# A change to a kernel

A Trainium2 kernel in raw Bass. Each change is traced through the code before it is run; then its result is given, and at the end why.

## The inputs

From the reference program:

~~~python
D_MODEL = 1024
BATCH = 1
SEQ = 1024
DEPTH = 1
D_MIX = D_MODEL
RWKV_HEAD = 64
RWKV_HEADS = 8
RWKV_WIDTH = RWKV_HEADS * RWKV_HEAD
DECAY_LORA = 64
ICLR_LORA = 64
GATE_LORA = 128
MLA_HEADS = 8
MLA_NOPE = 64
MLA_ROPE = 32
MLA_V = 64
MLA_WIDTH = MLA_HEADS * MLA_V
Q_LORA = 384
KV_LORA = 256
ROPE_BASE = 10000.0
ATTN_BLOCK = 128
D_FF = 4 * D_MODEL
ALPHA = (2 * DEPTH) ** 0.25
BETA = (8 * DEPTH) ** -0.25
LN_EPS = 1e-5
RMS_EPS = 1e-6
GN_EPS = 64e-5
RWKV_SPLITS = [RWKV_WIDTH, RWKV_WIDTH, RWKV_WIDTH, DECAY_LORA, ICLR_LORA, GATE_LORA]
MLA_SPLITS = [Q_LORA, KV_LORA, MLA_ROPE]
RWKV_COLS = sum(RWKV_SPLITS)
MLA_COLS = sum(MLA_SPLITS)
IN_COLS = RWKV_COLS + MLA_COLS
kernel_name = "hymba_rwkv7_mla_deepnorm_layer"
_drawn_inputs = setup_inputs
def setup_inputs(seed: int = 0) -> dict:
    key = jax.random.key(seed)
    ks = jax.random.split(key, 26)
    f32 = jnp.float32
    nrm = lambda k, shape, s: jax.random.normal(k, shape, f32) * s
    L = DEPTH
    x = jax.random.normal(ks[0], (BATCH, SEQ, D_MODEL), f32)
    offset = jax.random.randint(ks[1], (BATCH, 1), 0, 4096, dtype=jnp.int32)
    positions = (offset + jnp.arange(SEQ, dtype=jnp.int32)[None, :]).astype(jnp.int32)
    return {
        "x": x,
        "positions": positions,
        "w_in": nrm(ks[2], (L, D_MODEL, IN_COLS), D_MODEL ** -0.5),
        "shift_mu": jax.random.uniform(ks[3], (L, RWKV_COLS), f32),
        "decay_w0": jax.random.uniform(ks[4], (L, RWKV_WIDTH), f32, -5.0, 1.0),
        "decay_w2": nrm(ks[5], (L, DECAY_LORA, RWKV_WIDTH), 0.1),
        "iclr_a0": nrm(ks[6], (L, RWKV_WIDTH), 0.5),
        "iclr_a2": nrm(ks[7], (L, ICLR_LORA, RWKV_WIDTH), 0.1),
        "gate_g2": nrm(ks[8], (L, GATE_LORA, RWKV_WIDTH), GATE_LORA ** -0.5),
        "k_k": 0.85 + nrm(ks[9], (L, RWKV_WIDTH), 0.05),
        "k_a": 1.0 + nrm(ks[10], (L, RWKV_WIDTH), 0.05),
        "r_k": nrm(ks[11], (L, RWKV_HEADS, RWKV_HEAD), 0.1),
        "lnx_g": 1.0 + nrm(ks[12], (L, RWKV_WIDTH), 0.1),
        "lnx_b": nrm(ks[13], (L, RWKV_WIDTH), 0.01),
        "q_norm_g": 1.0 + nrm(ks[14], (L, Q_LORA), 0.1),
        "w_uq": nrm(ks[15], (L, Q_LORA, MLA_HEADS * (MLA_NOPE + MLA_ROPE)), Q_LORA ** -0.5),
        "kv_norm_g": 1.0 + nrm(ks[16], (L, KV_LORA), 0.1),
        "w_ukv": nrm(ks[17], (L, KV_LORA, MLA_HEADS * (MLA_NOPE + MLA_V)), KV_LORA ** -0.5),
        "w_out": nrm(ks[18], (L, D_MIX, D_MODEL), BETA * D_MIX ** -0.5),
        "ln1_g": 1.0 + nrm(ks[19], (L, D_MODEL), 0.1),
        "ln1_b": nrm(ks[20], (L, D_MODEL), 0.01),
        "w_ffn1": nrm(ks[21], (L, D_MODEL, D_FF), D_MODEL ** -0.5),
        "w_ffn2": nrm(ks[22], (L, D_FF, D_MODEL), BETA * D_FF ** -0.5),
        "ln2_g": 1.0 + nrm(ks[23], (L, D_MODEL), 0.1),
        "ln2_b": nrm(ks[24], (L, D_MODEL), 0.01),
    }
def setup_inputs(seed=0):
    import zlib
    import numpy as np
    out = dict(_drawn_inputs(seed))
    spreads = {}
    factors = {'decay_w2': 5.632,
     'k_k': 61.592,
     'k_a': 17.667,
     'lnx_g': 8.275,
     'lnx_b': 64.0,
     'q_norm_g': 8.0,
     'kv_norm_g': 7.917,
     'ln1_b': 5.671,
     'ln2_b': 5.711}
    for name, (base, spread) in spreads.items():
        noise = np.random.default_rng([zlib.crc32(name.encode()), seed]).standard_normal(out[name].shape)
        drawn = base * np.exp(spread * noise) if base else spread * noise
        out[name] = __import__('jax').numpy.asarray(drawn.astype(out[name].dtype))
    for name, factor in factors.items():
        out[name] = (out[name] * factor).astype(out[name].dtype)
    return out
~~~

## The kernel

This version passes the check below. Parts that the changes do not touch are left out, as marked.

~~~python
from contextlib import ExitStack
import numpy as np
import concourse.bass as bass
from concourse import mybir
ALU = mybir.AluOpType
ACT = mybir.ActivationFunctionType
F32 = mybir.dt.float32
F32R = mybir.dt.float32r
I32 = mybir.dt.int32
AX_X = mybir.AxisListType.X
P = 128
D = 1024
S = 1024
KT = D // P
TT = S // P
HALF = 512
# ... lines 17 to 20 left out
RT = RW // P
# ... lines 22 to 28 left out
CH = 64
NC_ = S // CH
EXP_M05 = float(np.exp(-0.5))
SCALE = float((HD + ROPE) ** -0.5)
# ... lines 33 to 36 left out
C_KK = C_A0 + RT
# ... lines 38 to 50 left out
class Steps:
    def __init__(self, sem):
        self.sem, self.base, self.n = sem, 0, 0
    def on(self, eng):
        self.eng, self.base, self.n = eng, self.base + self.n, 0
        return self
    def mark(self, ins):
        ins.then_inc(self.sem, 1)
        self.n += 1
        return self.n
    def wait(self, n=None):
        self.eng.wait_ge(self.sem, self.base + (self.n if n is None else n))
# ... lines 63 to 71 left out
    def at(self, name, kb, shape, dtype=F32):
        return self.nc.alloc_sbuf_tensor_at(name, shape, dtype, offset=BASE + int(kb * KB))
def sems(nc, ctx, *names):
    return [ctx.enter_context(nc.semaphore(n)) for n in names]
# ... lines 76 to 96 left out
        last = nc.tensor.matmul(out[:, c, tt, :], square[:, tt * P:(tt + 1) * P], ones_block[:, 0:P:HD],
                                start=True, stop=True)
    return last
def project_in(nc, mem, k, x, w_in, positions):
# ... lines 101 to 127 left out
    with ExitStack() as ctx:
        consts_in, cols_in, xT_ready, xhi_done, xlo_done, keep_done = sems(
# ... lines 130 to 143 left out
        def _(sp):
# ... lines 145 to 153 left out
            sp.dma_start(pos[:], positions.to_broadcast([P, S])).then_inc(pos_in, 16)
# ... lines 155 to 206 left out
        def _(act):
# ... lines 208 to 212 left out
            act.wait_ge(keep_done, 1)
            def pair(i, trip):
                for j in range(2):
                    act.wait_ge(slab_mm[j], trip + 1)
                    nc.scalar.activation(hT[:, 2 * i + j, :], ps[:, 2 * j:2 * j + 2, :].rearrange("p b n -> p (b n)"),
                                         ACT.Identity, scale=keep[:, bass.ds(2 * i + j, 1)]).then_inc(h_scaled[j], 1)
# ... lines 219 to 233 left out
            for n, (_, _, _, width) in enumerate(LATENTS):
                act.wait_ge(sum_mm, n + 1)
                act.wait_ge(init, 2)
                nc.scalar.activation(root[n][:], ps[:, 4 + 2 * n:6 + 2 * n, :].rearrange("p b n -> p (b n)"), ACT.Sqrt,
                                     scale=1.0 / width, bias=rms_eps[:]).then_inc(rooted, 1)
# ... lines 239 to 243 left out
            for c in range(RT):
                nc.scalar.activation(key_square[c][:], hT[:, T_K + c, :], ACT.Square,
                                     scale=cols[:, C_KK + c:C_KK + c + 1]).then_inc(keys_squared, 1)
# ... lines 247 to 252 left out
        def _(dve):
# ... lines 254 to 259 left out
            def mix(j, i, trip):
                dve.wait_ge(h_scaled[j], trip + 1)
                flat = ps[:, 2 * j:2 * j + 2, :].rearrange("p b n -> p (b n)")
                nc.vector.scalar_tensor_tensor(hT[:, 2 * i + j, 1:S], flat[:, 0:S - 1],
                                               cols[:, bass.ds(C_MU + 2 * i + j, 1)], hT[:, 2 * i + j, 1:S],
                                               ALU.mult, ALU.add).then_inc(h_mixed[j], 1)
# ... lines 266 to 269 left out
            def angles():
# ... lines 271 to 274 left out
                step.wait()
                step.mark(V.tensor_scalar(a, a, col(C_FREQ), None, ALU.mult))
                step.wait()
                step.mark(V.tensor_scalar(u, a, 1.0 / PI2, MAGIC, ALU.mult, ALU.add))
                step.wait()
                step.mark(V.tensor_scalar(u, u, MAGIC, None, ALU.subtract))
                for c in (C1, C2, C3):
                    step.wait()
                    step.mark(V.scalar_tensor_tensor(a, u, -c, a, ALU.mult, ALU.add))
                step.wait()
                step.mark(V.tensor_scalar(a, a, PI_BELOW, -PI_BELOW, ALU.min, ALU.max))
                step.wait()
                step.mark(V.scalar_tensor_tensor(turns[pe32, :], trig[pe32, :], -1.0, trig[pe32, :], ALU.mult, ALU.max))
                step.wait()
                V.tensor_scalar(trig[pe32, :], turns[pe32, :], -1.0, float(np.pi / 2), ALU.mult, ALU.add)\
                    .then_inc(sin_in, 1)
            def add_squares():
                for j in range(2):
                    dve.wait_ge(h_mixed[j], early)
                for n, (_, tiles, _, _) in enumerate(LATENTS):
                    dve.wait_ge(squared, n + 1)
                    for c in range(1, tiles):
                        if c > 1:
                            step.wait()
# ... lines 299 to 302 left out
            def rotate_key():
# ... lines 304 to 306 left out
                step.wait()
                step.mark(V.tensor_tensor(key_rot[pe32, :], hT[pe32, T_PE, :], trig[pe32, :], ALU.mult))
                step.mark(V.tensor_tensor(turns[pe32, :], hT[sw32, T_PE, :], trig[sw32, :], ALU.mult))
                step.wait()
                V.tensor_tensor(key_rot[pe32, :], key_rot[pe32, :], turns[pe32, :], ALU.add).then_inc(rotated, 1)
# ... lines 312 to 327 left out
            nc.vector.tensor_scalar(keep[:], cols[:, C_MU:C_MU + SLABS], -1.0, 1.0, ALU.mult, ALU.add)\
                .then_inc(keep_done, 1)
# ... lines 330 to 332 left out
            for a, b, extra in ((0, 1, angles), (1, 2, rotate_key), (2, 4, lambda: invert(0)),
                                (4, 5, lambda: (step.wait(), normalise(0), invert(1))),
                                (5, 6, lambda: (step.wait(), normalise(1)))):
# ... lines 336 to 340 left out
            step.wait()
# ... lines 342 to 344 left out
def mla(nc, mem, k, t):
    hT, cols, ident, ps = k.hT, k.cols, k.ident, k.ps
    ym_hi, ym_lo = k.ym_hi, k.ym_lo
# ... lines 348 to 369 left out
    T = ((2, 3), (4, 5))
# ... lines 371 to 376 stand in the diff
    TAKES += [(qt, (0, 1) if qt >= TT // 2 else ((TT - 1 - qt) % 2,)) for qt in S_ORDER] + [("m", (0, 1))]
# ... lines 378 to 382 left out
        return sum(b in banks for _, banks in TAKES[:names.index(what)])
# ... lines 384 to 390 stand in the diff
            "b_m_ready")
# ... lines 392 to 399 left out
        def _(sp):
            def load(h, p):
                sp.dma_start(w_uq[p][:], t["w_uq"][h]).then_inc(w_in[p], 16)
                sp.dma_start(w_ukv[p][:], t["w_ukv"][h]).then_inc(w_in[p], 16)
# ... lines 404 to 409 stand in the diff
                    load(2 * i + p, p)
        @block.tensor
        def _(pe):
# ... lines 413 to 425 left out
            def k_item(h, p):
                pe.wait_ge(q_pe_done, h + 1)
# ... lines 428 to 442 left out
            def s_item(h, p, qt):
# ... lines 444 to 446 left out
                for n, b in enumerate(BANKS[qt]):
                    take(h, qt, b)
                    keys = slice(n * HALF, min((n + 1) * HALF, (qt + 1) * P))
# ... lines 450 to 464 left out
            def st(h, p, kt):
# ... lines 466 to 470 left out
                for b in range(2):
# ... lines 472 to 476 left out
                    keys = slice(kt * P, (kt + 1) * P)
# ... lines 478 to 533 left out
        def _(act):
            def front(h, p, n):
                if n == 0:
                    for b in range(2):
                        act.wait_ge(item[b], USES[b] * h + nth("q", b) + 1)
                    nc.scalar.activation(q_hi[p][lo64, :], flat(A, lo64), ACT.Copy).then_inc(q_hi_done, 1)
                    if not (type(h) is int and h == 0):
                        act.wait_ge(q_ready, h)
                    nc.scalar.activation(q_pe[hi64, :], flat(A, hi64), ACT.Copy).then_inc(q_pe_done, 1)
                if n == 1:
                    for b in range(2):
                        act.wait_ge(item[b], USES[b] * h + nth("k", b) + 1)
                    nc.scalar.activation(k_hi[p][lo64, :], flat(A, lo64), ACT.Copy).then_inc(k_hi_done, 1)
# ... lines 547 to 553 left out
            def sweep(h, p, more):
                for kt in range(TT):
                    act.wait_ge(st_ready, TT * h + kt + 1)
                    act.wait_ge(pv_done, TT * h + kt - 2 + PROBS_FREE)
                    nc.scalar.activation(probs[kt % 3][:, kt * P:S], flat(T[kt % 2])[:, kt * P:S], ACT.Exp,
                                         scale=SCALE).then_inc(exp_done, 1)
# ... lines 560 to 569 left out
                nc.scalar.activation(att[:], flat(O), ACT.Copy).then_inc(o_read, 1)
# ... lines 571 to 577 left out
            sweep(NH - 1, 1, False)
        @block.vector
# ... lines 580 to 585 stand in the diff
            for p in range(2):
                last = V.tensor_tensor(k_lo[p][pe32, :], k.key_rot[pe32, :], k_hi[p][pe32, :].bitcast(F32), ALU.subtract)
# ... lines 588 to 596 left out
            def front_q(h, p, first=False):
                dve.wait_ge(q_hi_done, h + 1)
                low_part(q_lo[p], q_hi[p])
                dve.wait_ge(q_pe_done, h + 1)
# ... lines 601 to 609 left out
            def maxima(h, p):
                for qt in S_ORDER:
                    for n, b in enumerate(BANKS[qt]):
# ... lines 613 to 618 left out
                step.wait()
# ... lines 620 to 627 left out
            def leave(h, p):
                step.wait()
# ... lines 630 to 633 left out
            step.wait()
# ... lines 635 to 654 left out
        def _(pool):
            step = k.pool_steps.on(pool)
            G = nc.gpsimd
            def rotate(h, p):
                pool.wait_ge(rot_ready, 2 * h + 2)
                step.mark(G.tensor_tensor(q_hi[p][pe32, :], rot_a[pe32, :], rot_b[pe32, :], ALU.add))
                step.mark(G.tensor_tensor(rot_a[pe32, :], rot_a[pe32, :], rot_b[pe32, :], ALU.add))
                step.wait()
                G.tensor_tensor(q_lo[p][pe32, :], rot_a[pe32, :], q_hi[p][pe32, :].bitcast(F32), ALU.subtract)\
                    .then_inc(q_ready, 1)
            def store(h, p, i):
                rows = slice(64 * p, 64 * p + 64)
                pool.wait_ge(y_ready, h + 1 + ATT_FREE)
                step.mark(G.tensor_tensor(ym_hi[rows, i, :], y_full[rows, :], ones[rows, 0:1].to_broadcast([64, S]),
                                          ALU.mult))
                step.wait()
                G.tensor_tensor(ym_lo[rows, i, :], y_full[rows, :], ym_hi[rows, i, :].bitcast(F32), ALU.subtract)\
# ... lines 672 to 680 left out
            step.wait()
# ... lines 682 to 687 left out
            with pool.Fori(0, NH // 2 - 1) as i:
                step.enter(i, 6)
                for p in range(2):
# ... lines 691 to 696 stand in the diff
    step.mark(V.reciprocal(k.att_recip[0:HD, :], k.att[rows, :]))
    step.wait()
    step.mark(V.tensor_tensor(k.att_y[rows, :], k.att[0:HD, :], k.att_recip[0:HD, :], ALU.mult))
    step.wait()
    step.mark(V.tensor_copy(k.ym_hi[rows, tile, :], k.att_y[rows, :]))
    step.wait()
    step.mark(V.tensor_tensor(k.ym_lo[rows, tile, :], k.att_y[rows, :], k.ym_hi[rows, tile, :].bitcast(F32), ALU.subtract))
def widened(stats, wide, c):
    src = stats[:, c, :, :].rearrange("p t h -> p (t h)").rearrange("p (a o) -> p a o", o=1)
    return wide[:].rearrange("p (a d) -> p a d", d=HD), src.to_broadcast([P, 2 * TT, HD])
def spread_stats(nc, outs, wide, ident):
    for tt in range(TT):
        at = tt % 4 * P
        last = nc.tensor.matmul(outs[tt // 4][:, at:at + P], wide[:, tt * P:(tt + 1) * P], ident[:], start=True, stop=True)
    return last
SB = 16
def matrices(x):
    return x.rearrange("(c m p r j) -> c m p r j", c=RT, m=NC_, p=2, j=CH)[:, :, :, 0:CH, :]
def rwkv_inputs(nc, mem, k, t):
# ... lines 716 to 718 left out
    logw = [mem.at(f"logw{j}", 102 + 4 * j, [P, S]) for j in range(2)]
    rate = [mem.at(f"rate{j}", 110 + 4 * j, [P, S]) for j in range(RT)]
# ... lines 721 to 734 stand in the diff
    spare = mem.at("spare", 4.75, [P, 1])
    k.own_merge = mem.at("own_merge", 153, [P, 12, CH], I32)
    k.eye = mem.at("eye", 156, [P, CH])
    beta, cum, kk = k.beta, k.cum, k.kk
    flat = lambda b: ps[:, b:b + 2, :].rearrange("p b n -> p (b n)")
    SPREAD = (6, 4)
    with ExitStack() as ctx:
# ... lines 742 to 767 stand in the diff
            sp.dma_start(k.gate[:], t["gate_g2"]).then_inc(later_in, 16)
            sp.dma_start(k.chunk_mask[:], t["chunk_mask"]).then_inc(later_in, 16)
            for p in range(2):
# ... lines 771 to 803 stand in the diff
        def _(pe):
            def lora(c):
                for n, (done, free) in enumerate(((z_mm, logw_done), (a_mm, rate_done))):
# ... lines 807 to 811 left out
                    last.then_inc(done, 1)
# ... lines 813 to 822 stand in the diff
            pe.wait_ge(tanh_done, 1)
            lora(0)
# ... lines 825 to 839 stand in the diff
            for c in range(RT):
                act.wait_ge(z_mm, c + 1)
                if c >= 2:
                    act.wait_ge(cum_done, c - 1)
                nc.scalar.activation(logw[c % 2][:], flat(0), ACT.Sigmoid, bias=cols[:, C_W0 + c:C_W0 + c + 1])\
                    .then_inc(logw_done, 1)
                act.wait_ge(a_mm, c + 1)
                nc.scalar.activation(beta[:, c, :], flat(2), ACT.Sigmoid, bias=cols[:, C_A0 + c:C_A0 + c + 1])\
                    .then_inc(rate_done, 1)
                act.wait_ge(rate_done, c + 1)
                act.wait_ge(keep_done, 1)
                nc.scalar.activation(rate[c][:], beta[:, c, :], ACT.Identity, scale=cols[:, C_KA + c:C_KA + c + 1],
                                     bias=keep_a[:, c:c + 1]).then_inc(key_rate, 1)
# ... lines 853 to 870 stand in the diff
            V.tensor_scalar(keep_a[:], cols[:, C_KA:C_KA + RT], -1.0, 1.0, ALU.mult, ALU.add).then_inc(keep_done, 1)
            out, src = widened(norm, wide[0], 0)
            V.tensor_copy(out, src).then_inc(wide_done, 1)
# ... lines 874 to 881 stand in the diff
                dve.wait_ge(key_rate, c + 1)
                dve.wait_ge(spread, c + 1)
                V.scalar_tensor_tensor(kk[:, c, :], hT[:, T_K + c, :], cols[:, C_KK + c:C_KK + c + 1],
                                       flat(SPREAD[c % 2]), ALU.mult, ALU.mult).then_inc(kk_done, 1)
                dve.wait_ge(kk_done, c + 1)
                V.scalar_tensor_tensor(beta[:, c, :], beta[:, c, :], -1.0, kk[:, c, :], ALU.mult, ALU.mult)\
                    .then_inc(beta_done, 1)
            def decay_keys(c):
# ... lines 890 to 910 stand in the diff
            decay_sum(2)
# ... lines 912 to 929 stand in the diff
                pool.wait_ge(key_rate, c + 1)
                pool.wait_ge(kk_done, c + 1)
                nc.gpsimd.tensor_tensor(hT[:, T_K + c, :], hT[:, T_K + c, :], rate[c][:], ALU.mult)\
                    .then_inc(blend_done, 1)
            def widen(c):
                pool.wait_ge(wide_done, c)
                if c >= 2:
                    pool.wait_ge(spread, c - 1)
                out, src = widened(norm, wide[c % 2], c)
                nc.gpsimd.tensor_copy(out, src).then_inc(wide_done, 1)
            def undecay_beta(c):
# ... lines 941 to 965 stand in the diff
    at = [94.0]
    def new(name, shape, dtype=F32, copies=1):
        out = []
        size = -(-int(np.prod(shape[1:])) * 4 // 32) * 32 / KB
        for n in range(copies):
            out.append(mem.at(f"{name}{n}", at[0], shape, dtype))
            at[0] += size
        return out if copies > 1 else out[0]
    tile = [P, RT, CH]
    decay = new("decay", tile, copies=3)
    undecay = new("undecay", tile, copies=2)
    kd = new("k_undecayed", tile, copies=2)
    rd = new("r_decayed", tile, copies=3)
    ks = new("k_scores", [P, RT, 2, CH], copies=2)
# ... lines 980 to 983 left out
    bk_tok = new("bk_tok", [P, 2, RT, CH], copies=2)
# ... lines 985 to 992 left out
    own = (slice(0, 64), slice(64, P))
# ... lines 994 to 996 left out
    cols = lambda c: slice(c * CH, (c + 1) * CH)
    view = lambda bank, n=RT, at=0: ps[:, bank, at * CH:(at + n) * CH].rearrange("p (c n) -> p c n", n=CH)
    now = lambda m: slice(m * CH, (m + 1) * CH)
    with ExitStack() as ctx:
# ... lines 1001 to 1019 left out
        def _(pe):
# ... lines 1021 to 1069 left out
            def scores_step(m):
                q, a = m % 2, m % 3
                pe.wait_ge(kd_ready, m + 1)
                pe.wait_ge(rd_ready, m + 1)
                if m >= 1:
                    pe.wait_ge(sc_ready, m)
                for c in range(RT):
                    for p in range(2):
                        mm(ps[own[p], B_KS, cols(2 * c + A_)], kd[q][own[p], c, :], kk_all[own[p], c, now(m)],
                           start=True, stop=True)
                    for p in range(2):
                        mm(ps[own[p], B_KS, cols(2 * c + R)], kd[q][own[p], c, :], rd[a][own[p], c, :],
                           start=True, stop=True)
                    for p in range(2):
                        last = mm(ps[own[p], B_B, cols(c)], beta[own[p], c, now(m)], rd[a][own[p], c, :],
                                  start=True, stop=True)
                last.then_inc(scores_mm, 1)
            def transposes(m):
                q = m % 2
                if m >= 1:
                    pe.wait_ge(tok_ready, m)
                for c in range(RT):
                    for p in range(2):
                        mm(ps[own[p], B_BKT, cols(B * RT + c)], beta[own[p], c, now(m)], k.eye[own[p], :],
                           start=True, stop=True)
                    for p in range(2):
                        mm(ps[own[p], B_BKT, cols(K * RT + c)], kd[q][own[p], c, :], k.eye[own[p], :],
                           start=True, stop=True)
                    for p in range(2):
                        last = mm(ps[own[p], B_V, cols(c)], hT[own[p], T_V + c, now(m)], k.eye[own[p], :],
                                  start=True, stop=True)
                last.then_inc(tr_done, 1)
            def product(bank, lhsT, rhs_of, at=0):
                for c in range(RT):
                    for p in range(2):
                        last = mm(ps[own[p], bank, cols(at + c)], lhsT[own[p], c, :], rhs_of[own[p], c, :],
                                  start=True, stop=True)
                return last
            def stage(m, chain, ahead):
                n, z = m - 1, m % 3
                if ahead:
# ... lines 1111 to 1114 left out
                if ahead:
# ... lines 1116 to 1122 left out
                if ahead:
# ... lines 1124 to 1127 left out
                if ahead:
                    pe.wait_ge(t1_out, LEVELS * m + 2)
                    pe.wait_ge(xt_up, LEVELS * m + 1)
# ... lines 1131 to 1139 stand in the diff
        def _(act):
            A = nc.scalar.activation
            def exp_step(m):
# ... lines 1143 to 1146 left out
                A(decay[m % 3][:], cum[:, :, now(m)], ACT.Exp, scale=-EXP_M05)
                A(undecay[m % 2][:], cum[:, :, now(m)], ACT.Exp, scale=EXP_M05).then_inc(exps, 1)
# ... lines 1149 to 1161 left out
            def tokens_step(m):
                act.wait_ge(tr_done, m + 1)
                if m >= 2:
                    act.wait_ge(y_mm, m - 1)
                A(v_tok[m % 2][:], view(B_V), ACT.Copy).then_inc(v_ready, 1)
# ... lines 1167 to 1172 stand in the diff
                if m < NC_ - 1:
                    exp_step(m + 1)
                if m:
                    u_step(m - 1)
                if m < NC_:
# ... lines 1178 to 1184 stand in the diff
            V = nc.vector
            step = k.dve_steps.on(dve)
            def r_step(m):
# ... lines 1188 to 1190 left out
                V.tensor_tensor(rd[m % 3][:], hT[:, T_R:T_R + RT, now(m)], decay[m % 3][:], ALU.mult)\
# ... lines 1192 to 1197 left out
            def state_out(n):
                dve.wait_ge(s_mm, n + 1)
                step.mark(V.tensor_tensor(state_sum[:], state[n % 2][:], view(B_SA), ALU.add))
                step.wait()
                if n >= 1:
                    dve.wait_ge(y_mm, n)
                V.tensor_tensor(state[1 - n % 2][:], state_sum[:],
                                decay[n % 3][:, :, CH - 1:CH].to_broadcast([P, RT, CH]), ALU.mult)\
                    .then_inc(state_ready, 1)
            def merged(x, l, transposed):
                m01 = merge[:, 2 * l + transposed:2 * l + transposed + 1, :].to_broadcast([P, RT, CH])
                return V.copy_predicated(x[:], m01, view(B_X, at=transposed * XT0))
            def mask_step(m):
                q = m % 2
                dve.wait_ge(scores_mm, m + 1)
                if m >= 2:
                    dve.wait_ge(y_mm, m - 1)
                both = mask[:].rearrange("p (o n) -> p o n", o=1).to_broadcast([P, RT, P])
                until = mask[:, CH:P].rearrange("p (o n) -> p o n", o=1).to_broadcast([P, RT, CH])
                V.tensor_tensor(ks[q][:].rearrange("p c a t -> p c (a t)"),
                                ps[:, B_KS, :].rearrange("p (c n) -> p c n", n=P), both, ALU.mult)
# ... lines 1219 to 1224 stand in the diff
                if m < NC_:
                    dve.wait_ge(xt_mm, LEVELS * m + 1)
# ... lines 1227 to 1229 left out
                    state_out(m - 1)
                if m < NC_:
# ... lines 1232 to 1237 stand in the diff
        @block.gpsimd
        def _(pool):
            G = nc.gpsimd
            for m in range(NC_):
# ... lines 1242 to 1245 left out
                G.tensor_tensor(kd[m % 2][:], hT[:, T_K:T_K + RT, now(m)], undecay[m % 2][:], ALU.mult)\
                    .then_inc(kd_ready, 1)
def rwkv_outputs(nc, mem, k, t):
# ... lines 1249 to 1252 left out
    scale = mem.at("gn_scale", 158, [P, RT, TT, 2])
    gn_eps = mem.at("gn_eps", 4.5, [P, 1])
    flat = lambda b: ps[:, b:b + 2, :].rearrange("p b n -> p (b n)")
    MEAN, DOT, VAR = 0, 2, 4
    SPREAD, GATE = (0, 2), (4, 6)
    var = ps[:, VAR, 0:RT * TT * 2].rearrange("p (c t h) -> p c t h", c=RT, t=TT)
    with ExitStack() as ctx:
        init, mean_mm, dot_in, dot_mm, gate_mm, dev, bonus, sq_done, var_mm = sems(
            nc, ctx, "e_init", "e_mean_mm", "e_dot_in", "e_dot_mm", "e_gate_mm", "e_dev", "e_bonus", "e_sq", "e_var_mm")
        root_done, scaled, spread, done, hi_done, lo_done, wide_done, w_out_in = sems(
# ... lines 1263 to 1265 left out
        def _(sp):
            for kt, raw in enumerate(k.wout_raw):
# ... lines 1268 to 1270 left out
        def _(pe):
# ... lines 1272 to 1289 left out
            for c in range(RT):
# ... lines 1291 to 1300 left out
                spread_stats(nc, [ps[:, b, :], ps[:, b + 1, :]], square[c % 2], ident).then_inc(spread, 1)
        @block.scalar
        def _(act):
# ... lines 1304 to 1310 left out
            nc.scalar.activation(scale[:], var, ACT.Sqrt, scale=1.0 / HD, bias=gn_eps[:]).then_inc(root_done, 1)
            act.wait_ge(scaled, 1)
            for c in range(RT + 1):
                if c < RT:
                    if c >= 2:
                        act.wait_ge(spread, c - 1)
# ... lines 1317 to 1322 left out
        def _(dve):
# ... lines 1324 to 1330 left out
            for c in range(RT):
                dve.wait_ge(mean_mm, c + 1)
                V.scalar_tensor_tensor(y[:, c, :], flat(MEAN), -1.0 / HD, y[:, c, :], ALU.mult, ALU.add).then_inc(dev, 1)
# ... lines 1334 to 1336 left out
                V.tensor_tensor(dot[c][:], flat(DOT), hT[:, T_V + c, :], ALU.mult).then_inc(bonus, 1)
            dve.wait_ge(root_done, 1)
            V.reciprocal(scale[:], scale[:]).then_inc(scaled, 1)
            for c in range(RT):
                dve.wait_ge(spread, c + 1)
                step.mark(V.scalar_tensor_tensor(y[:, c, :], y[:, c, :], cols[:, C_LG + c:C_LG + c + 1],
                                                 flat(SPREAD[c % 2]), ALU.mult, ALU.mult))
                step.wait()
                step.mark(V.scalar_tensor_tensor(y[:, c, :], y[:, c, :], cols[:, C_LB + c:C_LB + c + 1], dot[c][:],
                                                 ALU.add, ALU.add))
                step.wait()
# ... lines 1348 to 1350 left out
                V.tensor_tensor(full[c % 2][:], flat(GATE[c % 2]), y[:, c, :], ALU.mult).then_inc(done, 1)
# ... lines 1352 to 1360 left out
def layer_norm_stats(nc, dve, step, rows, stats, mean_var):
    a = step.mark(nc.vector.bn_stats(stats[:, 0, :], rows[:, 0:HALF]))
    step.mark(nc.vector.bn_stats(stats[:, 1, :], rows[:, HALF:D]))
    step.wait()
    return nc.vector.bn_aggr(mean_var, stats[:].rearrange("p a n -> p (a n)"))
def mix_out(nc, mem, k, t):
# ... lines 1367 to 1378 left out
    with ExitStack() as ctx:
# ... lines 1380 to 1387 left out
        def _(sp):
# ... lines 1389 to 1391 left out
            sp.dma_start(gain[:], t["ln"][0:1, :].to_broadcast([P, D])).then_inc(rows_in, 16)
            sp.dma_start(bias[:], t["ln"][1:2, :].to_broadcast([P, D])).then_inc(rows_in, 16)
# ... lines 1394 to 1412 left out
            def transposes(h):
                pe.wait_ge(mixed, 6 if h == 0 else TT)
                pe.wait_ge(normed, (4, TT - 1)[h])
                if h:
                    pe.wait_ge(last_normed, 1)
                for kt in range(KT):
                    n = h * KT + kt
                    if n >= 4:
                        pe.wait_ge(xlo_done, n - 3)
                    for tt in range(4):
                        last = nc.tensor.transpose(ps[:, n % 4, tt * P:(tt + 1) * P],
                                                   x1[:, 4 * h + tt, kt * P:(kt + 1) * P], k.ident[:])
                    last.then_inc(xT_ready, 1)
# ... lines 1426 to 1447 left out
        def _(dve):
# ... lines 1449 to 1459 left out
            def low(h):
# ... lines 1461 to 1465 left out
            def normalise(tt):
                dve.wait_ge(sd_done, tt + 1)
                step.mark(V.reciprocal(sd[:, tt:tt + 1], sd[:, tt:tt + 1]))
                step.wait()
# ... lines 1470 to 1490 left out
            step.wait()
            V.scalar_tensor_tensor(last, last, sd[:, tt], bias[:], ALU.mult, ALU.add).then_inc(last_normed, 1)
            low(1)
        @block.gpsimd
        def _(pool):
# ... lines 1496 to 1498 left out
            for tt in range(TT - 1):
                pool.wait_ge(scaled, tt + 1)
                step.mark(G.tensor_tensor(x1[:, tt, :], x1[:, tt, :], gain[:], ALU.mult))
                step.wait()
                G.tensor_tensor(x1[:, tt, :], x1[:, tt, :], bias[:], ALU.add).then_inc(normed, 1)
def ffn(nc, mem, k, t, out):
# ... lines 1505 to 1524 left out
    flat = lambda b: ps[:, b:b + 2, :].rearrange("p b n -> p (b n)")
    with ExitStack() as ctx:
# ... lines 1527 to 1544 left out
        def _(sp):
            load2 = lambda g: sp.dma_start(w2_raw[:], t["w_ffn2"][g]).then_inc(w2_in, 16)
            load2(0)
            sp.dma_start(gain[:], t["ln"][2:3, :].to_broadcast([P, D])).then_inc(rows_in, 16)
            sp.dma_start(bias[:], t["ln"][3:4, :].to_broadcast([P, D])).then_inc(rows_in, 16)
# ... lines 1550 to 1591 left out
        def _(act):
            A = nc.scalar.activation
            act.sem_inc(relu_done, SLAB_FREE)
            def first(g, q):
                for j in range(GRP):
                    act.wait_ge(slab_mm[j], g + 1)
                    act.wait_ge(relu_free, GRP * (g - 1) + j + 1 + GRP)
                    A(relu[j][:], flat(2 * j), ACT.Relu).then_inc(relu_done, 1)
# ... lines 1600 to 1606 left out
            def scale(tt):
# ... lines 1608 to 1617 left out
        def _(dve):
# ... lines 1619 to 1636 left out
            def add(g, n):
# ... lines 1638 to 1640 left out
                return V.tensor_tensor(piece, ps[:, 4 + n % 4, :], piece, ALU.add).then_inc(added, 1)
# ... lines 1642 to 1660 left out
            step.wait()
# ... lines 1662 to 1669 left out
            def invert(tt):
                dve.wait_ge(sd_done, tt + 1)
                step.mark(V.reciprocal(sd[:, tt:tt + 1], sd[:, tt:tt + 1]))
                step.wait()
                V.scalar_tensor_tensor(mean_var[:, tt, 1:2], mean_var[:, tt, 0:1], -1.0, sd[:, tt:tt + 1],
                                       ALU.mult, ALU.mult).then_inc(inverted, 1)
            def finish(tt):
# ... lines 1677 to 1681 left out
                step.wait()
# ... lines 1683 to 1693 left out
        def _(pool):
# ... lines 1695 to 1697 left out
            for tt in (tt for tt in range(TT) if tt not in BY_DVE):
                pool.wait_ge(scaled, count(tt, False))
                step.mark(G.tensor_tensor(acc[:, tt, :], acc[:, tt, :], gain[:], ALU.mult))
                step.wait()
                G.tensor_tensor(acc[:, tt, :], acc[:, tt, :], bias[:], ALU.add).then_inc(normed[0], 1)
def build(nc, t, out, debug=None):
    mem = Memory(nc)
# ... lines 1705 to 1712 left out
    k.ym_lo = mem.at("ym_lo", 22, [P, RT, S], F32R)
    k.beta = mem.at("beta", 159, [P, RT, S])
    k.cum = mem.at("cum", 175, [P, RT, S])
    k.kk = mem.at("kk", 191, [P, RT, S])
# ... lines 1717 to 1738 left out
    with ExitStack() as ctx:
        k.dve_steps, k.pool_steps = (Steps(s) for s in sems(nc, ctx, "dve_steps", "pool_steps"))
# ... lines 1741 to 1754 left out
    last = np.concatenate([np.zeros((D, HD), np.float32), pe, pe[:, swap]], axis=1)
# ... lines 1756 to 1799 left out
~~~

## The check

Each version is built for the chip and then run in the instruction-level simulator with its race detector on. The run must end, and the outputs must be finite and agree with the reference within bounds. A version can fail by a data race, a semaphore race, a deadlock, NaN or inf, wrong values, a read of memory that it has not written, or a refusal by the build. The simulator fills memory that was never written with NaN and refuses most reads of bytes that still belong to an earlier tile.

## Change 1, to the kernel above

~~~diff
--- before.py
+++ after.py
@@ -371,6 +371,11 @@
     flat = lambda pair, rows=slice(0, P): ps[rows, pair[0]:pair[0] + 2, :].rearrange("p b n -> p (b n)")
     lo64, hi64, pe32, sw32 = slice(0, 64), slice(64, 128), slice(64, 96), slice(96, 128)
     ONE = slice(96, 97)
+    k.low_d, k.inv_d, k.inv_t_d = (nc.dram_tensor(n, [RT * P * SB * (CH + 1)], F32, kind="Internal").ap()
+                                   for n in ("low_d", "inv_d", "inv_t_d"))
+    zeros = ym_lo[:, RT - 1, :].bitcast(F32)
+    clear_parts = [rows[a:min(a + P, rows.shape[0]), :] for rows in (x.rearrange("(a d) -> a d", d=S) for x in (k.inv_d, k.inv_t_d))
+                   for a in range(0, rows.shape[0], P)]
     TURNS = {0: ("q", None), 1: ("k", None), 2: ("v", 7), 3: (6, 5), 4: (4, 3), 5: (2, 1), 6: (0, "m")}
     S_ORDER = [x for j in sorted(TURNS) for x in TURNS[j] if type(x) is int]
     TAKES = [("q", (0, 1)), ("k", (0, 1)), ("v", (0,))]
@@ -384,7 +389,7 @@
     with ExitStack() as ctx:
         in_sem, trig_ready, key_ready, causal_rr, ones_set = sems(
             nc, ctx, "b_in", "b_trig_ready", "b_key_ready", "b_causal_r", "b_ones_set")
-        q_pe_done, = sems(nc, ctx, "b_q_pe_done")
+        q_pe_done, zeroed, zeros_out = sems(nc, ctx, "b_q_pe_done", "b_zeroed", "b_zeros_out")
         w_in = sems(nc, ctx, "b_w_in0", "b_w_in1")
         q_hi_done, k_hi_done, rot_ready, q_ready, m_ready = sems(
             nc, ctx, "b_q_hi_done", "b_k_hi_done", "b_rot_ready", "b_q_ready",
@@ -404,6 +409,9 @@
             load(0, 0)
             sp.dma_start(causal[:], t["causal"]).then_inc(in_sem, 16)
             load(1, 1)
+            sp.wait_ge(zeroed, 1)
+            for part in clear_parts:
+                sp.dma_start(part, zeros[0:part.shape[0], :]).then_inc(zeros_out, 16)
             with sp.Fori(1, NH // 2) as i:
                 for p in range(2):
                     sp.wait_ge(item[0], USES[0] * (2 * i + p - 2) + nth("v", 0) + 1)
@@ -580,6 +588,7 @@
         def _(dve):
             step = k.dve_steps.on(dve)
             V = nc.vector
+            V.memset(zeros, 0.0).then_inc(zeroed, 1)
             for p in range(2):
                 step.mark(V.tensor_copy(k_hi[p][pe32, :], k.key_rot[pe32, :]))
             step.wait()
@@ -691,6 +700,7 @@
                     rotate(2 * i + 2 + p, p)
                     store(2 * i + p, p, i)
                 step.leave(NH // 2 - 1)
+            pool.wait_ge(zeros_out, 16 * len(clear_parts))
             store(NH - 2, 0, NH // 2 - 1)
 def last_head_leaves(nc, k, step):
     V, rows, tile = nc.vector, slice(HD, P), RT - 1
@@ -721,14 +731,11 @@
     norm = k.key_norm
     wide = [mem.at(f"norm_wide{c}", 126 + 4 * c, [P, S]) for c in range(2)]
     low = [mem.at(f"low_keys{j}", 134 + 4 * j, [P, NC_, CH]) for j in range(2)]
-    decay = mem.at("decay_tile", 142, [P, NC_, CH])
-    undecay = mem.at("undecay_tile", 146, [P, NC_, CH])
-    solve = [mem.at(f"solve{e}", kb, [P, SB, SB]) for e, kb in enumerate((150, 152))]
-    solved = [mem.at(f"solved{e}", kb, [P, SB, SB]) for e, kb in enumerate((151, 156.25))]
-    outer = [mem.at(f"outer{e}", 157.25 + 0.25 * e, [P, 64]) for e in range(2)]
-    zeros = mem.at("zeros", 187, [P, S])
-    k.low_d, k.inv_d, k.inv_t_d = (nc.dram_tensor(n, [RT * P * SB * (CH + 1)], F32, kind="Internal").ap()
-                                   for n in ("low_d", "inv_d", "inv_t_d"))
+    decay = [mem.at(f"decay_tile{j}", kb, [P, NC_, CH]) for j, kb in enumerate((142, 102))]
+    undecay = [mem.at(f"undecay_tile{j}", kb, [P, NC_, CH]) for j, kb in enumerate((146, 106))]
+    solve = mem.at("solve", 126, [P, RT, SB, SB])
+    solved = mem.at("solved", 130, [P, RT, SB, SB])
+    outer = mem.at("outer", 150, [P, RT, 64])
     blocks = lambda x, c: x.rearrange("(c n e) -> c n e", c=RT, n=P)[c][:, 0:SB * CH]\
         .rearrange("n (i j) -> n i j", j=CH)[:, :, 0:SB]
     keep_a = mem.at("keep_a", 4.25, [P, RT])
@@ -742,26 +749,13 @@
         loaded, tanh_done, z_mm, a_mm, logw_done, rate_done, spread, cum_done = sems(
             nc, ctx, "c_loaded", "c_tanh", "c_z_mm", "c_a_mm", "c_logw", "c_rate", "c_spread", "c_cum")
         kk_done, wide_done, blend_done, later_in = sems(nc, ctx, "c_kk_done", "c_wide", "c_blend", "c_later_in")
-        keep_done, key_rate, zeroed, zeros_out, decayed, keys_decayed, beta_done, beta_ready = sems(
-            nc, ctx, "c_keep", "c_key_rate", "c_zeroed", "c_zeros_out", "c_decayed", "c_keys_decayed", "c_beta",
+        keep_done, key_rate, decayed, keys_decayed, beta_done, beta_ready = sems(
+            nc, ctx, "c_keep", "c_key_rate", "c_decayed", "c_keys_decayed", "c_beta",
             "c_beta_ready")
-        low_mm, low_ready, low_out, x_out = sems(nc, ctx, "c_low_mm", "c_low_ready", "c_low_out", "c_x_out")
-        solve_in = sems(nc, ctx, "c_solve_in0", "c_solve_in1")
-        solve_done = sems(nc, ctx, "c_solved0", "c_solved1")
+        low_mm, low_ready, x_out = sems(nc, ctx, "c_low_mm", "c_low_ready", "c_x_out")
+        solve_in, solve_done = sems(nc, ctx, "c_solve_in", "c_solved")
+        low_out = sems(nc, ctx, "c_low_out0", "c_low_out1")
         block = ctx.enter_context(nc.Block())
-        def solve_blocks(V, e, step):
-            g, x, tmp = solve[e], solved[e], outer[e]
-            for j in range(SB - 2, 0, -1):
-                shape = [P, j, SB - 1 - j]
-                part = tmp[:, 0:j * (SB - 1 - j)].rearrange("p (a b) -> p a b", a=j)
-                step.mark(V.tensor_tensor(part, g[:, 0:j, j:j + 1].to_broadcast(shape),
-                                          g[:, j:j + 1, j + 1:SB].to_broadcast(shape), ALU.mult))
-                step.wait()
-                step.mark(V.tensor_tensor(g[:, 0:j, j + 1:SB], g[:, 0:j, j + 1:SB], part, ALU.add))
-                step.wait()
-            step.mark(V.memset(g[:].rearrange("p a b -> p (a b)")[:, 0:SB * SB:SB + 1], 1.0))
-            step.wait()
-            V.tensor_copy(x[:], g[:].rearrange("p a b -> p b a")).then_inc(solve_done[e], 1)
         @block.sync
         def _(sp):
             sp.dma_start(w_lora[:], t["w_lora"]).then_inc(loaded, 16)
@@ -771,33 +765,22 @@
                 own = slice(64 * p, 64 * p + 64)
                 sp.dma_start(k.own_merge[own, :, :], t["merge"][own, :, own]).then_inc(later_in, 16)
                 sp.dma_start(k.eye[own, :], t["ident"][own, own]).then_inc(later_in, 16)
-            sp.wait_ge(zeroed, 1)
-            for x in (k.inv_d, k.inv_t_d):
-                rows = x.rearrange("(a d) -> a d", d=S)
-                for a in range(0, rows.shape[0], P):
-                    n = min(P, rows.shape[0] - a)
-                    sp.dma_start(rows[a:a + n, :], zeros[0:n, :]).then_inc(zeros_out, 16)
-            def low_rows(c):
+            for c in range(RT):
                 sp.wait_ge(low_ready, c + 1)
                 for p in range(2):
                     own = slice(64 * p, 64 * p + 64)
                     sp.dma_start(matrices(k.low_d)[c, :, p].rearrange("m r j -> r m j"), low[c % 2][own, :, :])\
-                        .then_inc(low_out, 16)
-                sp.wait_ge(low_out, 32 * (c + 1))
-                if c >= 2:
-                    sp.wait_ge(x_out, 32 * (c - 1))
-                sp.dma_start(solve[c % 2][:], blocks(k.low_d, c)).then_inc(solve_in[c % 2], 16)
-            def solved_out(c):
-                sp.wait_ge(solve_done[c % 2], c // 2 + 1)
-                sp.dma_start(blocks(k.inv_t_d, c), solve[c % 2][:]).then_inc(x_out, 16)
-                sp.dma_start(blocks(k.inv_d, c), solved[c % 2][:]).then_inc(x_out, 16)
+                        .then_inc(low_out[c % 2], 16)
+                if c == 1:
+                    sp.wait_ge(spread, RT)
+                if c:
+                    sp.wait_ge(low_out[1 - c % 2], 32 * ((c - 1) // 2 + 1))
+                    sp.dma_start(solve[:, c - 1, :, :], blocks(k.low_d, c - 1)).then_inc(solve_in, 16)
+            sp.wait_ge(low_out[1], 32 * (RT // 2))
+            sp.dma_start(solve[:, RT - 1, :, :], blocks(k.low_d, RT - 1)).then_inc(solve_in, 16)
+            sp.wait_ge(solve_done, 1)
             for c in range(RT):
-                low_rows(c)
-                if c == 0:
-                    sp.wait_ge(zeros_out, 16 * 10)
-                else:
-                    solved_out(c - 1)
-            solved_out(RT - 1)
+                sp.dma_start(blocks(k.inv_t_d, c), solve[:, c, :, :]).then_inc(x_out, 16)
             sp.wait_ge(x_out, 32 * RT)
             sp.wait_ge(later_in, 96)
         @block.tensor
@@ -813,10 +796,12 @@
             def low_products(c):
                 pe.wait_ge(keys_decayed, c + 1)
                 pe.wait_ge(beta_ready, c + 1)
+                if c >= 2:
+                    pe.wait_ge(low_ready, c - 1)
                 for m in range(NC_):
                     for own in (slice(0, 64), slice(64, P)):
                         at = slice(m * CH, (m + 1) * CH)
-                        last = nc.tensor.matmul(flat(SPREAD[c % 2])[own, at], beta[own, c, at], kk[own, c, at],
+                        last = nc.tensor.matmul(flat(2 * (c % 2))[own, at], beta[own, c, at], kk[own, c, at],
                                                 start=True, stop=True)
                 last.then_inc(low_mm, 1)
             pe.wait_ge(loaded, 16)
@@ -825,15 +810,14 @@
             for c in range(RT):
                 if c < RT - 1:
                     lora(c + 1)
-                if c >= 2:
-                    low_products(c - 2)
                 pe.wait_ge(wide_done, c + 1)
                 if c >= 2:
-                    pe.wait_ge(low_ready, c - 1)
+                    pe.wait_ge(kk_done, c - 1)
                 b = SPREAD[c % 2]
                 spread_stats(nc, [ps[:, b, :], ps[:, b + 1, :]], wide[c % 2], ident).then_inc(spread, 1)
-            low_products(RT - 2)
-            low_products(RT - 1)
+            pe.wait_ge(rate_done, RT)
+            for c in range(RT):
+                low_products(c)
         @block.scalar
         def _(act):
             nc.scalar.activation(hT[0:64, T_WA, :], hT[0:64, T_WA, :], ACT.Tanh).then_inc(tanh_done, 1)
@@ -853,18 +837,22 @@
             nc.scalar.activation(hT[:, T_G, :], hT[:, T_G, :], ACT.Sigmoid)
             for c in range(RT):
                 act.wait_ge(cum_done, c + 1)
-                if c:
-                    act.wait_ge(keys_decayed, c)
-                    act.wait_ge(beta_ready, c)
+                if c == 1:
+                    act.wait_ge(cum_done, RT)
+                if c >= 2:
+                    act.wait_ge(keys_decayed, c - 1)
+                    act.wait_ge(beta_ready, c - 1)
                 tile = cum[:, c, :].rearrange("p (n t) -> p n t", t=CH)
-                nc.scalar.activation(decay[:], tile, ACT.Exp, scale=-EXP_M05).then_inc(decayed, 1)
-                nc.scalar.activation(undecay[:], tile, ACT.Exp, scale=EXP_M05).then_inc(decayed, 1)
+                nc.scalar.activation(decay[c % 2][:], tile, ACT.Exp, scale=-EXP_M05).then_inc(decayed, 1)
+                nc.scalar.activation(undecay[c % 2][:], tile, ACT.Exp, scale=EXP_M05).then_inc(decayed, 1)
+            act.wait_ge(solve_done, 2)
+            for c in range(RT):
+                act.dma_start(blocks(k.inv_d, c), solved[:, c, :, :]).then_inc(x_out, 16)
         @block.vector
         def _(dve):
             V = nc.vector
             step = k.dve_steps.on(dve)
             V.memset(k.one[:], 1.0)
-            V.memset(zeros[:], 0.0).then_inc(zeroed, 1)
             step.mark(V.memset(reset[:], 1.0))
             step.wait()
             V.memset(reset[:].rearrange("p (n c) -> p n c", c=CH)[:, :, 0:1], 0.0)
@@ -874,8 +862,6 @@
             last_head_leaves(nc, k, step)
             def decay_sum(c):
                 dve.wait_ge(logw_done, c + 1)
-                if c == RT - 1:
-                    dve.wait_ge(zeros_out, 16 * 10)
                 V.tensor_tensor_scan(cum[:, c, :], reset[:], logw[c % 2][:], 0.0, ALU.mult, ALU.add).then_inc(cum_done, 1)
             def keys(c):
                 dve.wait_ge(rate_done, c + 1)
@@ -890,21 +876,31 @@
                 dve.wait_ge(decayed, 2 * c + 1)
                 dve.wait_ge(beta_done, c + 1)
                 tile = kk[:, c, :].rearrange("p (n t) -> p n t", t=CH)
-                V.tensor_tensor(tile[:, :, 1:CH], tile[:, :, 1:CH], decay[:, :, 0:CH - 1], ALU.mult)\
+                V.tensor_tensor(tile[:, :, 1:CH], tile[:, :, 1:CH], decay[c % 2][:, :, 0:CH - 1], ALU.mult)\
                     .then_inc(keys_decayed, 1)
             def mask_low(c):
                 dve.wait_ge(low_mm, c + 1)
                 dve.wait_ge(later_in, 96)
                 if c >= 2:
-                    dve.wait_ge(low_out, 32 * (c - 1))
+                    dve.wait_ge(low_out[c % 2], 32 * (c // 2))
                 strict = k.chunk_mask[:, 0:CH].rearrange("p (o n) -> p o n", o=1).to_broadcast([P, NC_, CH])
-                V.tensor_tensor(low[c % 2][:], flat(SPREAD[c % 2]).rearrange("p (n t) -> p n t", t=CH), strict,
+                V.tensor_tensor(low[c % 2][:], flat(2 * (c % 2)).rearrange("p (n t) -> p n t", t=CH), strict,
                                 ALU.mult).then_inc(low_ready, 1)
-            def solve_odd(c):
-                dve.wait_ge(solve_in[1], 16 * (c // 2 + 1))
-                if c >= 2:
-                    dve.wait_ge(x_out, 32 * (c - 1))
-                solve_blocks(V, 1, step)
+            def solve_blocks():
+                dve.wait_ge(solve_in, 16 * RT)
+                for j in range(SB - 2, 0, -1):
+                    shape = [P, RT, j, SB - 1 - j]
+                    part = outer[:, :, 0:j * (SB - 1 - j)].rearrange("p c (a b) -> p c a b", a=j)
+                    step.mark(V.tensor_tensor(part, solve[:, :, 0:j, j:j + 1].to_broadcast(shape),
+                                              solve[:, :, j:j + 1, j + 1:SB].to_broadcast(shape), ALU.mult))
+                    step.wait()
+                    rest = solve[:, :, 0:j, j + 1:SB]
+                    step.mark(V.tensor_tensor(rest, rest, part, ALU.add))
+                    step.wait()
+                flat_rows = solve[:].rearrange("p c a b -> p c (a b)")
+                V.memset(flat_rows[:, :, 0:SB * SB:SB + 1], 1.0).then_inc(solve_done, 1)
+                dve.wait_ge(solve_done, 1)
+                V.tensor_copy(solved[:], solve[:].rearrange("p c a b -> p c b a")).then_inc(solve_done, 1)
             decay_sum(0)
             decay_sum(1)
             keys(0)
@@ -912,18 +908,17 @@
             keys(1)
             decay_sum(3)
             decay_keys(0)
+            keys(2)
             decay_keys(1)
             mask_low(0)
-            keys(2)
-            mask_low(1)
             keys(3)
             decay_keys(2)
+            mask_low(1)
+            decay_keys(3)
+            mask_low(2)
+            mask_low(3)
             V.tensor_tensor(hT[:, T_K + RT - 1, :], hT[:, T_K + RT - 1, :], rate[RT - 1][:], ALU.mult)
-            mask_low(2)
-            decay_keys(3)
-            solve_odd(1)
-            mask_low(3)
-            solve_odd(3)
+            solve_blocks()
         @block.gpsimd
         def _(pool):
             def blend(c):
@@ -941,25 +936,15 @@
                 pool.wait_ge(decayed, 2 * c + 2)
                 pool.wait_ge(beta_done, c + 1)
                 tile = beta[:, c, :].rearrange("p (n t) -> p n t", t=CH)
-                nc.gpsimd.tensor_tensor(tile, tile, undecay[:], ALU.mult).then_inc(beta_ready, 1)
-            def solve_even(c):
-                pool.wait_ge(solve_in[0], 16 * (c // 2 + 1))
-                if c >= 2:
-                    pool.wait_ge(x_out, 32 * (c - 1))
-                solve_blocks(nc.gpsimd, 0, step)
-            step = k.pool_steps.on(pool)
+                nc.gpsimd.tensor_tensor(tile, tile, undecay[c % 2][:], ALU.mult).then_inc(beta_ready, 1)
             widen(1)
+            blend(0)
             widen(2)
             widen(3)
-            blend(0)
-            undecay_beta(0)
+            for c in range(RT):
+                undecay_beta(c)
             blend(1)
-            undecay_beta(1)
-            undecay_beta(2)
             blend(2)
-            undecay_beta(3)
-            solve_even(0)
-            solve_even(2)
 def rwkv_chunks(nc, mem, k):
     ident, ps = k.ident, k.ps
     hT, cum, kk_all, beta, mask, merge = k.hT, k.cum, k.kk, k.beta, k.chunk_mask, k.own_merge
@@ -1131,9 +1116,11 @@
                     product(B_X, prod, inv_t[z], XT0).then_inc(xt_mm, 1)
                 if chain:
                     y_step(n)
-                if ahead:
+                if ahead and m:
                     scores_step(m)
                     transposes(m)
+            scores_step(0)
+            transposes(0)
             for m in range(NC_ + 1):
                 stage(m, m > 0, m < NC_)
         @block.scalar
@@ -1167,6 +1154,7 @@
                 A(bk_tok[m % 2][:].rearrange("p a c n -> p (a c) n"), view(B_BKT, 2 * RT), ACT.Copy)\
                     .then_inc(tok_ready, 1)
             exp_step(0)
+            tokens_step(0)
             for m in range(NC_ + 1):
                 if m < NC_:
                     product_out(LEVELS * m)
@@ -1178,7 +1166,7 @@
                     product_out(LEVELS * m + 1)
                 if m:
                     y_leave(m - 1)
-                if m < NC_:
+                if 0 < m < NC_:
                     tokens_step(m)
         @block.vector
         def _(dve):
@@ -1219,6 +1207,7 @@
                 V.tensor_tensor(bs[q][:], view(B_B), until, ALU.mult).then_inc(sc_ready, 1)
             V.memset(state[0][:], 0.0).then_inc(state_ready, 1)
             r_step(0)
+            mask_step(0)
             for m in range(NC_ + 1):
                 if m:
                     rhs_out(m - 1)
@@ -1232,6 +1221,7 @@
                     dve.wait_ge(xt_mm, LEVELS * m + 2)
                     dve.wait_ge(xt_up, LEVELS * m + 1)
                     merged(inv_t[m % 3], FIRST + 1, 1).then_inc(xt_up, 1)
+                if 0 < m < NC_:
                     mask_step(m)
                 if m < NC_ - 1:
                     r_step(m + 1)
~~~

### Trace

1. The diff, in order.
 - mla: `inv_d`, `inv_t_d` and `low_d` are created here; `zeros` becomes an F32 view of `ym_lo[:, 3, :]`; `clear_parts` lists the clears.
 - mla: semaphores `zeroed` and `zeros_out`; SP clears DRAM; DVE memsets; Pool waits before its last store.
 - rwkv_inputs: two `decay`/`undecay` tiles (142/102, 146/106), `solve` at 126, `solved` at 130, `outer` at 150; old `zeros` gone.
 - `low_out` is split by parity, and there is one `solve_in` and one `solve_done`. SP and ACT share the stores counted by `x_out`.
 - PE low products move to banks 0-3 and after all spreads. The ACT, DVE and Pool orders change, and one DVE solve covers all four tiles.
 - rwkv_chunks: step 0 of scores, transposes, tokens and mask moves before the loops.

2. Clears. Each DRAM tensor has 4*128*16*65 = 532480 elements, 520 rows of 1024: four parts of 128 and one of 8. Two tensors give 10 parts, so the target is 160. `V.memset(zeros, 0.0).then_inc(zeroed, 1)` precedes the SP reads through `sp.wait_ge(zeroed, 1)`. Who else writes `ym_lo` tile 3? The Fori stores use i = 0..2. The store with i = 3 follows `pool.wait_ge(zeros_out, 16 * len(clear_parts))`. Rows 64-127 of tile 3 are written by `last_head_leaves` in a later block, which Pool's wait also holds back. Both halves are covered, and the stores into `inv_d` also come in that later block.

3. Is the F32 memset of an F32R tensor a build matter? The view is bitcast and read only by DMA; all its bytes are rewritten as F32R before mix_out. The Trainium skill does not say that such a view is refused. This remains a small doubt.

4. Space in rwkv_inputs. `solve` is 4*256*4 bytes = 4 KiB at 126-130, over `wide[0]`; `solved` at 130-134 is over `wide[1]`. `outer` is 1 KiB, 150-151, below `own_merge` at 153. Its largest product is 7*8 = 56, within 64. `decay[1]` at 102-106 and `undecay[1]` at 106-110 cover exactly `logw[0]` and `logw[1]`.

5. Can ACT overwrite `logw` before the scans read it? The c = 1 exps follow `act.wait_ge(cum_done, RT)`, so all four scans have ended. For c = 2 ACT waits `keys_decayed` 1 and `beta_ready` 1, the readers of tile 0; for c = 3 both are 2. The double buffer holds.

6. Can the solve load overwrite `wide` under PE? SP's first `solve` DMA is at c = 1, after `sp.wait_ge(spread, RT)`. All widen writes precede spread 4. `solved` is written by DVE after `solve_in` 64, which SP issues behind that same wait.

7. PSUM. Low products now write `flat(2 * (c % 2))`, the lora banks. Is ACT's last read of `flat(0)` over? Low product 0 waits `rate_done` 4, which covers `flat(2)`. It also waits `keys_decayed` 1, whose DVE instruction follows `decay_sum(3)`, and that waited `logw_done` 4. Both reads are ordered. Product 2 waits `low_ready` 1 and product 3 waits 2, so the masks have read their banks. `spread_stats` in banks 6-7 and 4-5 waits `kk_done` c-1 from c = 2: 1, then 2, the keys reads of the same pair. No bank is shared unordered.

8. `low_out` values. c = 0 raises `low_out[0]` to 32. At c = 1 SP issues `low_out[1]`, then waits `low_out[0]` >= 32. At c = 2 it waits `low_out[1]` >= 32; at c = 3 `low_out[0]` >= 64; at the end `low_out[1]` >= 64. DVE `mask_low(2)` waits `low_out[0]` >= 32, and the next increments to that semaphore need `low_ready` 3, made by that same mask. `mask_low(3)` is alike. The Trainium skill's warning about two in-flight DMAs filling one count is met, since every threshold is the full total issued so far on its semaphore.

9. Deadlock walk. DVE scans 0 and 1; keys 0 needs spread 1. Scan 2 needs lora(2), issued after spread 0. Keys 1 needs spread 2, from Pool widen(1). Scan 3 needs lora(3), issued after spread 1. decay_keys(0) needs ACT's first exp, with no later DVE work. Pool's blend(0) needs kk_done 1 only, so widen(2) and widen(3) follow. Keys 2 needs spread 3, whose wait is kk_done 1. decay_keys(1) needs decayed 3; cum_done 4 is already there. mask_low(0) needs spread 4 (kk_done 2), rate_done 4, keys_decayed 1 and beta_ready 1: all earlier. decay_keys(2) needs decayed 5, met by keys_decayed 1. mask_low(1) needs keys_decayed 2. decay_keys(3) needs decayed 7, met by count 2. mask_low(2) and (3) need low_mm 3 and 4, with beta_ready from the Pool loop. SP at c = 1 waits spread 4 before keys 3 is required by anything. No cycle appears.

10. In-place data. keys(c) waits `key_rate` c+1, so ACT has read beta. Blends wait kk_done and key_rate; tile 3's multiplication stands after keys(3) on DVE. Undecay of beta waits beta_done. Nothing reads the old contents afterwards.

11. The solve. For j = 14, shape is [P,4,14,1]; j = 7, [P,4,7,8]; j = 1, [P,4,1,14]. Each operand has partitions plus three free dims, within the skill's three 3-D patterns for tensor_tensor if free dims are counted, which its start address plus channel count scheme supports. The product and add have `step.wait()` between them, and the next product follows another. The diagonal memset takes `0:256:17`, 16 elements per tile. It raises `solve_done` to 1, DVE waits, then the transposed copy raises 2. SP reads `solve` after 1 (only reads overlap); ACT reads `solved` after 2. Stores total 4*16 + 4*16 = 128 = `32 * RT`, awaited by SP.
 Targets match the old ones: `inv_t_d` from `solve`, `inv_d` from `solved`. Removing the Pool steps removes their marks together with their waits.

12. Chunks. PE's `scores_step(0)` needs kd_ready 1 and rd_ready 1; ACT `exp_step(0)` and DVE `r_step(0)` precede the moved calls, and Pool is separate. `mask_step(0)` needs scores_mm 1; `tokens_step(0)` needs tr_done 1; PE issues both before stage 0. The guards `ahead and m` and `0 < m < NC_` prevent repeats, so counts stay m+1. Could masks of step 0 collide with stage 0 products? Steady stages already issue products of m+1 right after scores of m, with the masks concurrent. The bank constants are in left-out lines, and no printed line contradicts this.

13. Forecast: no printed path fails. The riskiest new access is the exp writes over `logw`, closed by `act.wait_ge(cum_done, RT)`; next is reuse of banks 0-3, closed by `pe.wait_ge(rate_done, RT)` and the keys_decayed chain. Residual doubt lies in unseen aliases, bank constants and the F32R view. A pass is expected.

Verdict before the run: it passes the check (chance of passing: 84 in 100).

### Result

The version passed the check. It also gave the right result on a Trainium2 chip.

## Why change 1 passed

A near version failed with a semaphore race:

~~~text
SemaphoreRace: DVE (I-3076) waits for semaphore $188 c_low_out >= 32, which can be met by SP (I-2722) (incremented it to 16), SP (I-2723) (incremented it to 32) and also by SP (I-2725) (incremented it to 48), SP (I-2726) (incremented it to 64): on hardware the wait may pass after either.
~~~

From that version to this one:

~~~diff
--- before.py
+++ after.py
@@ -753,6 +753,7 @@
             nc, ctx, "c_keep", "c_key_rate", "c_decayed", "c_keys_decayed", "c_beta",
             "c_beta_ready")
-        low_mm, low_ready, low_out, x_out = sems(nc, ctx, "c_low_mm", "c_low_ready", "c_low_out", "c_x_out")
+        low_mm, low_ready, x_out = sems(nc, ctx, "c_low_mm", "c_low_ready", "c_x_out")
         solve_in, solve_done = sems(nc, ctx, "c_solve_in", "c_solved")
+        low_out = sems(nc, ctx, "c_low_out0", "c_low_out1")
         block = ctx.enter_context(nc.Block())
         @block.sync
@@ -770,11 +771,11 @@
                     own = slice(64 * p, 64 * p + 64)
                     sp.dma_start(matrices(k.low_d)[c, :, p].rearrange("m r j -> r m j"), low[c % 2][own, :, :])\
-                        .then_inc(low_out, 16)
+                        .then_inc(low_out[c % 2], 16)
                 if c == 1:
                     sp.wait_ge(spread, RT)
                 if c:
-                    sp.wait_ge(low_out, 32 * c)
+                    sp.wait_ge(low_out[1 - c % 2], 32 * ((c - 1) // 2 + 1))
                     sp.dma_start(solve[:, c - 1, :, :], blocks(k.low_d, c - 1)).then_inc(solve_in, 16)
-            sp.wait_ge(low_out, 32 * RT)
+            sp.wait_ge(low_out[1], 32 * (RT // 2))
             sp.dma_start(solve[:, RT - 1, :, :], blocks(k.low_d, RT - 1)).then_inc(solve_in, 16)
             sp.wait_ge(solve_done, 1)
@@ -882,5 +883,5 @@
                 dve.wait_ge(later_in, 96)
                 if c >= 2:
-                    dve.wait_ge(low_out, 32 * (c - 1))
+                    dve.wait_ge(low_out[c % 2], 32 * (c // 2))
                 strict = k.chunk_mask[:, 0:CH].rearrange("p (o n) -> p o n", o=1).to_broadcast([P, NC_, CH])
                 V.tensor_tensor(low[c % 2][:], flat(2 * (c % 2)).rearrange("p (n t) -> p n t", t=CH), strict,
~~~

The easiest break was the count of the `low_d` stores. The old SP code waited `sp.wait_ge(low_out, 32 * (c + 1))` before the next tile's stores, so one semaphore sufficed. The change issues tile c's two stores before waiting for tile c-1's.

The near version kept one `low_out`. Its `mask_low(2)` waited `32 * (c - 1)` = 32. The message says this value can be met by I-2722 and I-2723, and also by I-2725 and I-2726; these are likely the stores of tiles 0 and 1. Tile 1's increments could stand in for tile 0's while `low[0]` is still being read.

`.then_inc(low_out[c % 2], 16)` prevents that. `mask_low(2)` waits `low_out[0]` >= 32, and only tile 0's stores have raised it. Tile 2's stores need `low_ready` 3, which that mask makes. `mask_low(3)` is held in the same way on `low_out[1]`. SP's own waits are 32 on `low_out[0]`, 32 on `low_out[1]`, 64 on `low_out[0]` and 64 on `low_out[1]`, each the full total issued there.

The deciding rule is in the message and on the Trainium skill's DMA page: two DMAs in flight on one semaphore can fill each other's count. The near version on a chip is not run.

The trace in hindsight. The forecast was right. Step 8 decided it: it recounted both parities and showed that `low_ready` holds back the next increments. Step 9 is false in two details. It says "Pool's blend(0) needs kk_done 1 only", but `blend` also has `pool.wait_ge(key_rate, c + 1)`, here 1; ACT raises it without waiting for Pool, so no cycle forms. It also says that SP at c = 1 waits for spread 4 before keys 3 is required by anything, but SP first waits `low_ready` 2, which `mask_low(1)` raises, and that stands after `keys(3)` in the DVE order; of the keys steps spread 4 needs only those up to `kk_done` 2, so again no cycle forms. Step 12 rested on bank constants and step bodies in left-out lines, and the pass settles it for the simulator. The build and run also settle step 3's doubt about the F32 view of an F32R tensor.

To carry over. When a change issues the next tile's DMAs before the wait for the previous tile's, check that every increment which a wait on their shared semaphore does not count is ordered after that wait or after the increments that it counts; otherwise look for a semaphore per buffer slot, with the next increments held behind the waiter.
